# A change to a kernel

A Trainium2 kernel in Tile. Each change is traced through the code before it is run; then its result is given, and at the end why.

## The inputs

From the reference program:

~~~python
D_MODEL = 1024
BATCH = 1
SEQ = 256
DEPTH = 1
CONV_WIDTH = 512
CONV_KERNEL = 31
N_HEADS = 8
QK_NOPE_DIM = 64
QK_ROPE_DIM = 32
V_HEAD_DIM = 64
Q_LORA_RANK = 384
KV_LORA_RANK = 256
ROPE_THETA = 10000.0
Q_BLOCK = 128
QK_HEAD_DIM = QK_NOPE_DIM + QK_ROPE_DIM
MLA_WIDTH = N_HEADS * V_HEAD_DIM
D_FF = 2816
FFN_KERNEL = 3
N_BRANCHES = 2
NORM_EPS = 1e-6
IN_SPLITS = (2 * CONV_WIDTH, Q_LORA_RANK, KV_LORA_RANK, QK_ROPE_DIM, N_BRANCHES * D_MODEL)
D_IN = 2 * CONV_WIDTH + Q_LORA_RANK + KV_LORA_RANK + QK_ROPE_DIM + N_BRANCHES * D_MODEL
DEPTH_2 = 2
N_META = 16
N_MIXERS = 2
SB_HEADS = 16
SB_HEAD_DIM = D_MODEL // SB_HEADS
LRU_WIDTH = D_MODEL
LRU_BLOCKS = 8
LRU_BLOCK_DIM = LRU_WIDTH // LRU_BLOCKS
CONV_WIDTH_2 = 4
LRU_C = 8.0
D_FF_2 = 4 * D_MODEL
EPS = 1e-6
N_SB_LAYERS = (DEPTH_2 + 1) // 2
N_LRU_LAYERS = DEPTH_2 // 2
_drawn_inputs = setup_inputs
def setup_inputs(seed=0):
    out = dict(first_inputs(seed))
    for name, value in second_inputs(seed + 1).items():
        if name != "x":
            out[name + "_2"] = value
    return out
def setup_inputs(seed=0):
    import zlib
    import numpy as np
    out = dict(_drawn_inputs(seed))
    spreads = {}
    factors = {'norm1_g': 5.263,
     'conv_dw_b': 2.981,
     'conv_ln_g': 4.969,
     'conv_ln_b': 5.7,
     'b_conv_out': 3.214,
     'q_norm_g': 8.0,
     'kv_norm_g': 8.0,
     'norm2_g': 3.275,
     'ffn_dw_b': 3.198,
     'norm_mix_2': 3.075,
     'lru_conv_b_2': 24.9,
     'lru_b_rg_2': 124.831,
     'lru_b_ig_2': 29.64,
     'norm_final_2': 23.736,
     'norm_mlp_2': 4.487}
    for name, (base, spread) in spreads.items():
        noise = np.random.default_rng([zlib.crc32(name.encode()), seed]).standard_normal(out[name].shape)
        drawn = base * np.exp(spread * noise) if base else spread * noise
        out[name] = __import__('jax').numpy.asarray(drawn.astype(out[name].dtype))
    for name, factor in factors.items():
        out[name] = (out[name] * factor).astype(out[name].dtype)
    return out
~~~

## The kernel

This version passes the check below. Parts that the changes do not touch are left out, as marked.

~~~python
from collections import deque
from contextlib import ExitStack
import numpy as np
import concourse.bass as bass
import concourse.tile as tile
from concourse import mybir
F32 = mybir.dt.float32
F32R = mybir.dt.float32r
I32 = mybir.dt.int32
AF = mybir.ActivationFunctionType
ALU = mybir.AluOpType
AX = mybir.AxisListType
EVERYWHERE = {AF.Identity, AF.Copy, AF.Square, AF.Abs, AF.Relu}
PSUM = bass.MemoryType.PSUM
P = 128
D = 1024
S = 256
NM = 16
T = S + NM
KD = D // P
EPS = 1e-6
UB = 16
HB = 8
N_RAW = 3
N_SPLIT = 6
LOOK = 4
GELU_AT = 4
Y_AT = {4: (0,), 5: (1, 2), 6: (3, 4, 5), 7: (6, 7)}
REC_GATES = {5: (0, 1, 2), 6: (3, 4), 7: (5, 6)}
NATIVE = {"w_uq", "w_ukv"}
DMA_GATES = (0, 3, 5, 7, 9, 11, 13, 15)
NB = (3, 3, 2, 1, 5, 14)
WARM = 12
SCAN_N = 2
SCAN_AT = {2: (0, 1), 3: (2, 3), 4: (4, 5), 5: (6, 7)}
TAIL = 6
AHEAD = 1
ABREAST = 3
UP_ABREAST = 1
REC_ABREAST = 2
HEADS = 8
FF = 2816
NFF = FF // P
SB_HEADS = 16
NH2 = 4096 // P
MLA_SCALE = 96.0 ** -0.5
NEG = -1e30
VEC = {}
_off = 0
for _n, _c in (("norm1_g", 8), ("conv_dw_w", 4 * 31), ("conv_dw_b", 4), ("conv_ln_g", 4),
               ("conv_ln_b", 4), ("b_conv_out", 8), ("q_norm_g", 3), ("kv_norm_g", 2),
               ("norm2_g", 8), ("ffn_dw_w", 3 * 44), ("ffn_dw_b", 44), ("norm_f_g", 8),
               ("mix0", 8), ("mix1", 8), ("mlp0", 8), ("mlp1", 8), ("lru_conv_w", 32),
               ("lru_conv_b", 8), ("lru_b_rg", 8), ("lru_b_ig", 8), ("lru_lambda", 8),
               ):
    VEC[_n] = (_off, _c)
    _off += _c
NVEC = _off
CST = {}
_off = 0
for _n, _c in (("ident", 128), ("negtri", 128), ("comb", 128), ("mask", 288),
               ("freq", 1), ("phase", 1), ("turn", 1)):
    CST[_n] = (_off, _c)
    _off += _c
NCST = _off
def constants():
    c = np.zeros((P, NCST), np.float32)
    def put(name, a):
        o, n = CST[name]
        c[:, o:o + n] = a
    i = np.arange(P)
    put("ident", np.eye(P))
    put("negtri", -(i[:, None] >= i[None, :]).astype(np.float32))
    comb = np.zeros((P, P), np.float32)
    for r in range(64, 128):
        comb[r, 64 + (r % 32)] = 1.0
        comb[r, 96 + (r % 32)] = 1.0
    put("comb", comb)
    tri = np.where(i[:, None] >= i[None, :], NEG, 0.0)
    mask = np.zeros((P, 288))
    mask[:, 0:16] = tri[:, :16]
    mask[:, 16:144] = tri
    mask[:, 144:272] = tri
    put("mask", mask)
    inv = (1.0 / (np.float32(10000.0) ** (np.arange(0, 32, 2, dtype=np.float32) / np.float32(32)))).astype(np.float32)
    f = np.zeros(P, np.float32)
    ph = np.full(P, np.pi / 2, np.float32)
    for r in range(64, 128):
        f[r] = inv[r % 16]
    ph[96:112] = np.pi
    ph[112:128] = 0.0
    put("freq", f[:, None])
    put("phase", ph[:, None])
    put("turn", ph[:, None] / (2 * np.pi) - 0.01)
    return c
def cut(*sizes):
    edges = np.cumsum((0,) + sizes)
    assert edges[-1] == 8
    return [list(range(a, b)) for a, b in zip(edges, edges[1:])]
GROUPS = {
    "w_mla": cut(4, 1, 1, 1, 1), "w_co": cut(4, 1, 1, 1, 1), "w_out": cut(4, 1, 1, 1, 1),
    "w_down": cut(2, 1, 1, 1, 1, 1, 1), "sb_o": cut(5, 1, 1, 1), "down0": cut(2, 1, 1, 1, 1, 1, 1),
    "lru_out": cut(6, 1, 1),
}
def weight_plan():
    plan = []
    def cols(name, c0, nk):
        for k in range(nk):
            plan.append((name, k, c0))
    def cols_abreast(name, c0s, nk):
        for k in range(nk):
            for c0 in c0s:
                plan.append((name, k, c0))
    def groups(name, nk):
        for ms in GROUPS[name]:
            for k in range(nk):
                for m in ms:
                    plan.append((name, k, m * P))
    cols_abreast("w_a", [10 * P, 6 * P], 8)
    for c in range(1, 4):
        cols("w_a", (6 + 4 + c) * P, 8)
        cols("w_a", (6 + c) * P, 8)
    for m in range(6):
        cols("w_a", m * P, 8)
    for m in range(8):
        cols("w_uq", m * P, 3)
    for m in range(4):
        cols("w_ukv", m * P, 2)
    for k in range(2):
        for m in range(4):
            plan.append(("w_ukv", k, 512 + m * P))
    for m in range(16):
        cols("w_g", (14 + m) * P, 8)
    groups("w_mla", 4)
    groups("w_co", 4)
    groups("w_out", 8)
    cols_abreast("w_up", [(i % 2 * NFF + i // 2) * P for i in range(2 * UP_ABREAST)], 8)
    for j in range(UP_ABREAST, NFF):
        cols("w_up", j * P, 8)
        cols("w_up", FF + j * P, 8)
    groups("w_down", NFF)
    cols_abreast("sb_qkv", [s * D for s in range(3)], 8)
    for p in range(1, 8):
        for s in range(3):
            cols("sb_qkv", s * D + p * P, 8)
    groups("sb_o", 8)
    cols_abreast("up0", [m * P for m in range(ABREAST)], 8)
    for m in range(ABREAST, NH2):
        cols("up0", m * P, 8)
    groups("down0", NH2)
    cols_abreast("lru_in", [D + m * P for m in range(REC_ABREAST)], 8)
    for m in range(REC_ABREAST, 8):
        cols("lru_in", D + m * P, 8)
    for m in range(8):
        cols("lru_in", m * P, 8)
    groups("lru_out", 8)
    cols_abreast("up1", [m * P for m in range(ABREAST)], 8)
    for m in range(ABREAST, NH2):
        cols("up1", m * P, 8)
    for k in range(NH2):
        for m in range(8):
            plan.append(("down1", k, m * P))
    return plan
PLAN = weight_plan()
NBLK = len(PLAN)
NU = (NBLK + UB - 1) // UB
FAST = (2, 3, 5, 7, 8, 10, 12)
DOWN1 = next(i for i, e in enumerate(PLAN) if e[0] == "down1") // HB
def items():
    out = []
    for h in range(NBLK // HB):
        j, odd = divmod(h - DOWN1, 2)
        if h < DOWN1 or j not in FAST:
            out.append(("half", h))
        elif odd:
            out.extend((("m21", h), ("s12", h), ("s34", h)))
        else:
            out.append(("top", h))
    return out
ITEMS = items()
GATE0 = next(i for i, e in enumerate(PLAN) if e[0] == "w_g") // HB
BY_DMA = {GATE0 + m for m in DMA_GATES}
class Stream:
    def __init__(self, nc, w_ap, raw_pool, split_pool):
        self.nc, self.w = nc, w_ap
        self.raw_pool, self.split_pool = raw_pool, split_pool
        self.raw, self.half, self.done = {}, {}, {}
        self.n_dma = self.n_half = self.pos = 0
        self.nhalf = (NBLK + HB - 1) // HB
    def dma(self):
        u = self.n_dma
        if u >= NU:
            return
        t = self.raw_pool.tile([P, UB * P], F32, tag="raw", name=f"raw{u}")
        n = min(UB, NBLK - u * UB) * P
        step = n // 2 if u == 1 else n
        for o in range(0, n, step):
            self.nc.sync.dma_start(out=t[:, o:o + step], in_=self.w[u][:, o:o + step])
        self.raw[u] = t
        self.done[u] = 0
        self.n_dma += 1
    def dma_first(self):
        t = self.raw[0] = self.raw_pool.tile([P, UB * P], F32, tag="raw", name="raw0")
        self.done[0] = 0
        self.n_dma = 1
        for o in range(0, UB * P, 512):
            self.nc.sync.dma_start(out=t[:, o:o + 512], in_=self.w[0][:, o:o + 512])
            yield
    def parts(self, h, src, n, step):
        hi, lo = self.half[h]
        for q in range(0, n, step):
            r = slice(q, q + step)
            self.nc.scalar.copy(out=hi[:, r], in_=src[:, r])
            self.nc.vector.tensor_tensor(out=lo[:, r], in0=src[:, r], in1=hi[:, r].bitcast(F32),
                                         op=ALU.subtract)
    def first_part(self, raw, i):
        hi, lo = self.half[i // 2]
        r = slice(i % 2 * 512, i % 2 * 512 + 512)
        src = raw[:, i * 512:(i + 1) * 512]
        self.nc.scalar.copy(out=hi[:, r], in_=src)
        self.nc.vector.tensor_tensor(out=lo[:, r], in0=src, in1=hi[:, r].bitcast(F32), op=ALU.subtract)
    def native(self, h):
        return PLAN[h * HB][0] in NATIVE
    def source(self, h):
        per = UB // HB
        u = h // per
        while self.n_dma <= u:
            self.dma()
        o = (h % per) * HB * P
        return self.raw[u][:, o:o + HB * P]
    def sums(self, h):
        (m11, m12), (m21, m22) = ((x[:, 0:512], x[:, 512:1024]) for x in (self.source(h - 1), self.source(h)))
        t = self.sum_tile()
        for i, (x, y) in enumerate(((m21, m22), (m12, m22), (t[:, 0:512], m12), (t[:, 1024:1536], m11))):
            self.nc.vector.tensor_tensor(out=t[:, i * 512:(i + 1) * 512], in0=x, in1=y, op=ALU.add)
        return t
    def split(self):
# ... lines 238 to 247 left out
        else:
            hi = self.split_pool.tile([P, HB * P], F32R, tag="wh", name=f"wh{i}")
            lo = self.split_pool.tile([P, HB * P], F32R, tag="wl", name=f"wl{i}")
# ... lines 251 to 272 left out
    def refill(self):
        per = UB // HB
        while self.raw:
            u = min(self.raw)
            if self.done[u] < min(per, self.nhalf - u * per):
                break
            del self.raw[u]
            self.dma()
    def ahead(self, look=LOOK):
        self.refill()
        while self.n_half < self.pos // HB + look:
            if not self.split():
                break
    def take(self, key, n=1):
# ... lines 287 to 301 left out
def build(tc, wall, x_t, meta_t, pos, vec, cst, gw, g_fin, out):
    nc = tc.nc
    ctx = ExitStack()
    with ctx:
        ctx.enter_context(tc.manual_schedule(engines={mybir.EngineType.PE, mybir.EngineType.SP}))
        enter = ctx.enter_context
        raw_pool = enter(tc.tile_pool(name="raw", bufs=N_RAW))
        split_pool = enter(tc.tile_pool(name="split", bufs=N_SPLIT))
        one = enter(tc.tile_pool(name="one", bufs=1))
        row = enter(tc.tile_pool(name="row", bufs=1))
        tmp = enter(tc.tile_pool(name="tmp", bufs=2))
        ps = enter(tc.tile_pool(name="ps", bufs=1, space=PSUM))
        bg = deque()
        def psum(tag, bufs):
            return ps.tile([P, 512], F32, tag="ps", bufs=8, name="ps_" + tag)
        def mm_tile():
            return psum("mm", 3)
        def t272(tag, bufs=2, dt=F32):
            return tmp.tile([P, T], dt, tag=tag, bufs=bufs, name=tag)
        vec_t = one.tile([P, NVEC], F32, name="vec_t")
        cst_t = one.tile([P, NCST], F32, name="cst_t")
        xres = one.tile([P, KD, T], F32, name="xres")
        w = Stream(nc, wall, raw_pool, split_pool)
        def v(name, i=0, n=1):
            o, _ = VEC[name]
            return vec_t[:, o + i:o + i + n]
        def c(name):
            o, n = CST[name]
            return cst_t[:, o:o + n]
        ident = c("ident")
        ones = one.tile([P, P], F32, name="ones")
        ident_r = one.tile([P, P], F32R, name="ident_r")
        nones_r = one.tile([P, P], F32R, name="nones_r")
        ntri_r = one.tile([P, P], F32R, name="ntri_r")
        mask_r = one.tile([P, 288], F32R, name="mask_r")
        def tables(name):
            i = nc.scalar.preload_act_table_set(name)
            tc.stamp_issue_order_token(i.ins, "tables")
        def act(out, in_, func, **kw):
            i = nc.scalar.activation(out=out, in_=in_, func=func, **kw)
            if func not in EVERYWHERE:
                tc.stamp_issue_order_token(i.ins, "tables")
            return i
        def operand(tag, n=KD):
            h = one.tile([P, n, T], F32R, tag=tag + "h", name=tag + "h")
            l = one.tile([P, n, T], F32R, tag=tag + "l", name=tag + "l")
            return h, l
        def split(src, hi, lo):
            nc.scalar.copy(out=hi, in_=src)
            nc.vector.tensor_tensor(out=lo, in0=src, in1=hi.bitcast(F32), op=ALU.subtract)
        def split_v(src, hi, lo):
            nc.vector.tensor_copy(hi, src)
            nc.vector.tensor_tensor(out=lo, in0=src, in1=hi.bitcast(F32), op=ALU.subtract)
        def split_g(src, g, hi, lo):
            act(out=hi, in_=src, func=AF.Identity, scale=g)
            nc.vector.scalar_tensor_tensor(out=lo, in0=src, scalar=g, in1=hi.bitcast(F32),
                                           op0=ALU.mult, op1=ALU.subtract)
        def split_c(src, k, hi, lo):
            act(out=hi, in_=src, func=AF.Identity, scale=k)
            nc.vector.scalar_tensor_tensor(out=lo, in0=src, scalar=k, in1=hi.bitcast(F32),
                                           op0=ALU.mult, op1=ALU.subtract)
        def tt(out_, a, b, op=ALU.mult):
            return nc.vector.tensor_tensor(out=out_, in0=a, in1=b, op=op)
        def stt(out_, a, s, b, op0, op1):
            return nc.vector.scalar_tensor_tensor(out=out_, in0=a, scalar=s, in1=b, op0=op0, op1=op1)
        def mm(out_, lhsT, rhs, start, stop):
            nc.tensor.matmul(out=out_, lhsT=lhsT, rhs=rhs, start=start, stop=stop,
                             skip_group_check=True)
        def product(out_, key, x, start, stop):
            wh, wl = w.take(key)
            if wl is None:
                mm(out_, wh, x, start, stop)
                return
            xh, xl = x
            mm(out_, wh, xh, start, False)
            mm(out_, wl, xh, False, False)
            mm(out_, wh, xl, False, stop)
        def linear(name, col, xs, nk, out_, n_bg=0, look=LOOK):
            w.ahead(look)
            for k in range(nk):
                product(out_, (name, k, col), xs(k), k == 0, k == nk - 1)
            w.ahead(look)
            for _ in range(min(n_bg, len(bg))):
                bg.popleft()()
        def linears(name, cols, xs, nk, outs, look=LOOK):
            w.ahead(look)
            for k in range(nk):
                for col, out_ in zip(cols, outs):
                    product(out_, (name, k, col), xs(k), k == 0, k == nk - 1)
                w.ahead(look)
        def linear_groups(name, xs, nk, n, each, between=None):
            for ms in GROUPS[name]:
                outs = {m: mm_tile() for m in ms}
                w.ahead()
                for k in range(nk):
                    if between:
                        between(ms[0], k)
                    for m in ms:
                        product(outs[m][:, :n], (name, k, m * P), xs(k), k == 0, k == nk - 1)
                    if k % 2:
                        w.ahead()
                w.ahead()
                for m in ms:
                    each(m, outs[m][:, :n])
        def sq_acc(acc, src, first, scale=1.0):
            n = src.shape[-1]
            if first:
                act(out=acc, in_=src, func=AF.Square, scale=scale)
                return
            s = t272("sq")
            act(out=s[:, :n], in_=src, func=AF.Square, scale=scale)
            tt(acc, acc, s[:, :n], ALU.add)
        def rsqrt_row(total, dst, n_feat, bias=None):
            bias = eps_t if bias is None else bias
            r = t272("rt", 1)
            n = dst.shape[-1]
            act(out=r[:, :n], in_=total, func=AF.Ln, scale=1.0 / n_feat, bias=bias)
            act(out=dst, in_=r[:, :n], func=AF.Exp, scale=-0.5)
            q = t272("sq")
            act(out=r[:, :n], in_=total, func=AF.Identity, scale=1.0 / n_feat, bias=bias)
            i = act(out=q[:, :n], in_=dst, func=AF.Square)
            tc.stamp_issue_order_token(i.ins, "tables")
            stt(q[:, :n], q[:, :n], -0.5, r[:, :n], ALU.mult, ALU.mult)
            stt(dst, q[:, :n], 1.5, dst, ALU.add, ALU.mult)
        def rms_row(acc, dst, n_feat):
            n = dst.shape[-1]
            t = psum("tr", 2)
            mm(t[:, :n], ones, acc, True, True)
            rsqrt_row(t[:, :n], dst, n_feat)
        eps_t = one.tile([P, 1], F32, name="eps_t")
        eps2_t = one.tile([P, 1], F32, name="eps2_t")
        eps_ones = one.tile([P, P], F32, name="eps_ones")
        pos_i = one.tile([P, S], I32, name="pos_i")
        R = NM
        rstd = t272("rstd", 1)
        ah, al = operand("A")
        with tc.manual_schedule(), tc.tile_pool(name="pro", bufs=1) as pro:
            nc.scalar.dma_start(out=vec_t[:, 0:8], in_=vec[:, 0:8])
            first = w.dma_first()
            for k, _ in zip(range(0, KD, 2), first):
                nc.sync.dma_start(out=xres[:, k:k + 2, R:], in_=x_t[:, k:k + 2, :])
            w.dma()
            nc.sync.dma_start(out=vec_t[:, 8:], in_=vec[:, 8:])
            w.dma()
            nc.sync.dma_start(out=pos_i, in_=pos)
            nc.sync.dma_start(out=cst_t, in_=cst)
            nc.vector.memset(ones, 1.0)
            nc.vector.memset(eps_t, EPS)
            nc.gpsimd.memset(eps2_t, EPS * EPS)
            nc.gpsimd.memset(eps_ones, EPS)
            warm = psum("z", 2)
            for i in range(WARM):
                mm(warm[:, :P], ones, ones, True, True)
            tables("natural_log_exp_and_others")
            sq = [pro.tile([P, 2, S], F32, tag="sq%d" % k, name="sq%d" % k) for k in range(4)]
            def x_split(k):
                split_g(xres[:, k, R:], v("norm1_g", k), ah[:, k, :S], al[:, k, :S])
            w.split()
            raw0 = w.raw[0]
            w.split()
            for i in range(4):
                w.first_part(raw0, i)
                x_split(2 * i)
                x_split(2 * i + 1)
            w.split()
            for k in range(2):
                act(out=sq[k], in_=xres[:, 2 * k:2 * k + 2, R:], func=AF.Square)
            tt(sq[0], sq[0], sq[1], ALU.add)
            w.split()
            for k in range(2, 4):
                act(out=sq[k], in_=xres[:, 2 * k:2 * k + 2, R:], func=AF.Square)
            for k in range(2, 4):
                tt(sq[0], sq[0], sq[k], ALU.add)
            sq0 = t272("acc", 1)[:, :S]
            tt(sq0, sq[0][:, 0, :], sq[0][:, 1, :], ALU.add)
        def xa(k):
            return ah[:, k, :S], al[:, k, :S]
        b1 = ExitStack()
        ph = b1.enter_context(tc.tile_pool(name="ph", bufs=1))
        def pt(shape, name, dt=F32, bufs=1):
            return ph.tile(shape, dt, tag=name, name=name, bufs=bufs)
        upad = pt([P, 4, S + 30], "upad")
        cacc = pt([P, 4, S], "cacc")
        t1 = pt([P, 8, S], "t1")
        t2 = pt([P, 8, S], "t2")
        qp = pt([P, HEADS, S], "qp")
        kp = pt([P, HEADS, S], "kp")
        vt = pt([P, 2, 512], "vt")
        cs = pt([P, S], "cs")
        qc = pt([P, 5, S], "qc")
        if not {"w_uq", "w_ukv"} <= NATIVE:
            qh = pt([P, 5, S], "qh", F32R)
            ql = pt([P, 5, S], "ql", F32R)
        whalf = pt([P, 4 * 31], "whalf")
        nc.gpsimd.memset(upad, 0.0)
        ang = pt([P, S], "csq")
        rnd = pt([P, S], "kvr")
        def rope_factors():
            nc.vector.tensor_scalar(out=ang, in0=pos_i, scalar1=c("freq"), scalar2=None, op0=ALU.mult)
            nc.vector.tensor_scalar(out=rnd, in0=ang, scalar1=float(np.float32(1 / (2 * np.pi))),
                                    scalar2=c("turn"), op0=ALU.mult, op1=ALU.add)
            nc.vector.tensor_scalar(out=rnd, in0=rnd, scalar1=12582912.0, scalar2=-12582912.0,
                                    op0=ALU.add, op1=ALU.add)
            c1 = 6.28125
            c2 = float(np.float32(np.floor((2 * np.pi - c1) * 2 ** 21) / 2 ** 21))
            c3 = float(np.float32(2 * np.pi - c1 - c2))
            for cc in (c1, c2, c3):
                stt(ang, rnd, -cc, ang, ALU.mult, ALU.add)
            nc.vector.tensor_scalar(out=ang, in0=ang, scalar1=c("phase"), scalar2=None, op0=ALU.add)
            nc.vector.tensor_scalar(out=rnd, in0=ang, scalar1=3.1415925, scalar2=None, op0=ALU.is_gt)
            for cc in (c1, 2 * np.pi - c1):
                stt(ang, rnd, -cc, ang, ALU.mult, ALU.add)
            nc.vector.tensor_scalar(out=ang, in0=ang, scalar1=3.1415925, scalar2=-3.1415925,
                                    op0=ALU.min, op1=ALU.max)
            act(out=cs, in_=ang, func=AF.Sin)
        nc.vector.tensor_scalar(out=whalf, in0=v("conv_dw_w", 0, 124), scalar1=0.5, scalar2=None,
                                op0=ALU.mult)
        def paced(i):
            tc.stamp_issue_order_token(i.ins, "conv")
        def conv_tap(ch, j):
            wj = whalf[:, ch * 31 + j:ch * 31 + j + 1]
            if j == 0:
                act(out=cacc[:, ch, :], in_=upad[:, ch, 0:S], func=AF.Identity,
                                     scale=wj, bias=v("conv_dw_b", ch))
            else:
                paced(nc.vector.scalar_tensor_tensor(
                    out=cacc[:, ch, :], in0=upad[:, ch, j:j + S], scalar=wj, in1=cacc[:, ch, :],
                    op0=ALU.mult, op1=ALU.add))
        def glu(ch, tg, pv):
            stt(tg[:, :S], tg[:, :S], 1.0, pv[:, :S], ALU.add, ALU.mult)
            paced(tt(upad[:, ch, 15:15 + S], tg[:, :S], rstd[:, :S]))
            for j in range(31):
                bg.append(lambda ch=ch, j=j: conv_tap(ch, j))
        for ch in range(4):
            pg, pv = mm_tile(), mm_tile()
            if ch == 0:
                linears("w_a", [10 * P, 6 * P], xa, 8, [pg[:, :S], pv[:, :S]])
            else:
                linear("w_a", (10 + ch) * P, xa, 8, pg[:, :S], n_bg=NB[0])
            tg = t272("ta", 3)
            def gate(tg=tg, pg=pg):
                paced(tt(tg[:, :S], pg[:, :S], rstd[:, :S]))
                act(out=tg[:, :S], in_=tg[:, :S], func=AF.Tanh, scale=0.5)
            if ch == 0:
                held = (tg, pv, gate)
                continue
            if ch > 1:
                gate()
            linear("w_a", (6 + ch) * P, xa, 8, pv[:, :S], n_bg=NB[0])
            if ch == 1:
                t = psum("tr", 2)
                mm(t[:, :S], ones, sq0, True, True)
                rsqrt_row(t[:, :S], rstd[:, :S], D)
                tables("exp_and_others")
                held[2]()
                glu(0, held[0], held[1])
                gate()
            glu(ch, tg, pv)
        tables("trig_and_small")
        rope_factors()
        tables("natural_log_exp_and_others")
        ssq = [psum("tr", 2), psum("tr", 2)]
        sqs = []
        def add_sq(m):
            mm(ssq[int(m >= 3)][:, :S], ones, sqs[m][:, :S], m in (0, 3), m in (2, 4))
        for m in range(5):
            p_ = mm_tile()
            linear("w_a", m * P, xa, 8, p_[:, :S], n_bg=NB[1])
            g = v("q_norm_g", m) if m < 3 else v("kv_norm_g", m - 3)
            act(out=qc[:, m, :], in_=p_[:, :S], func=AF.Identity, scale=g)
            s_ = pt([P, S], "sqq", bufs=3)
            act(out=s_, in_=p_[:, :S], func=AF.Square)
            if m < 3 and "w_uq" not in NATIVE:
                split(qc[:, m, :], qh[:, m, :], ql[:, m, :])
            if m > 1:
                add_sq(m - 2)
            sqs.append(s_)
        kr_p = mm_tile()
        linear("w_a", 5 * P, xa, 8, kr_p[:, :S], n_bg=NB[1])
        csr = pt([P, S], "csr")
        tt(csr, cs, rstd[:, :S])
        krp = pt([P, S], "krp")
        tt(krp, kr_p[:, :S], csr)
        add_sq(3)
        add_sq(4)
        csq = pt([P, S], "csq")
        kvr = pt([P, S], "kvr")
        for t, n, dst in ((ssq[0], 384, csq), (ssq[1], 256, kvr)):
            q = t272("xn")
            tt(q[:, :S], t[:, :S], rstd[:, :S])
            tt(q[:, :S], q[:, :S], rstd[:, :S])
            rsqrt_row(q[:, :S], dst, n)
        tt(csq, csq, csr)
        tt(kvr, kvr, rstd[:, :S])
        for m in range(3, 5):
            tt(qc[:, m, :], qc[:, m, :], kvr)
            if "w_ukv" not in NATIVE:
                split(qc[:, m, :], qh[:, m, :], ql[:, m, :])
        def xq(k):
            return qc[:, k, :] if "w_uq" in NATIVE else (qh[:, k, :], ql[:, k, :])
        def xkv(k):
            return qc[:, 3 + k, :] if "w_ukv" in NATIVE else (qh[:, 3 + k, :], ql[:, 3 + k, :])
        tables("exp_and_others")
        for h in range(HEADS):
            p_ = mm_tile()
            linear("w_uq", h * P, xq, 3, p_[:, :S], n_bg=NB[2], look=N_SPLIT)
            paced(stt(qp[:, h, :], p_[:, :S], MLA_SCALE, csq, ALU.mult, ALU.mult))
        kr2 = psum("tr", 2)
        mm(kr2[:, :S], c("comb"), krp, True, True)
        nc.scalar.copy(out=kp[64:128, :, :], in_=kr2[64:128, None, :S].to_broadcast([64, HEADS, S]))
        for m in range(4):
            p_ = mm_tile()
            linear("w_ukv", m * P, xkv, 2, p_[:, :S], n_bg=NB[3], look=N_SPLIT)
            nc.scalar.copy(out=kp[0:64, 2 * m, :], in_=p_[0:64, :S])
            nc.scalar.copy(out=kp[0:64, 2 * m + 1, :], in_=p_[64:128, :S])
        pv2 = [mm_tile(), mm_tile()]
        for k in range(2):
            wh, wl = w.take("w_ukv", 4)
            for a in range(2):
                ra = slice(a * P, (a + 1) * P)
                if wl is None:
                    mm(pv2[a], xkv(k)[:, ra], wh, k == 0, k == 1)
                    continue
                xh, xl = xkv(k)
                mm(pv2[a], xh[:, ra], wh, k == 0, False)
                mm(pv2[a], xh[:, ra], wl, False, False)
                mm(pv2[a], xl[:, ra], wh, False, k == 1)
        for a in range(2):
            nc.scalar.copy(out=vt[:, a, :], in_=pv2[a])
        if "w_mla" in NATIVE:
            ob = pt([P, 4, S], "ob")
        else:
            bh, bl = pt([P, 4, S], "bh", F32R), pt([P, 4, S], "bl", F32R)
        def scores(h):
            z = psum("z", 2)
            for a in range(2):
                mm(z[:, a * S:(a + 1) * S], qp[:, h, a * P:(a + 1) * P], kp[:, h, :], True, True)
            nmx = tmp.tile([P, 2], F32, tag="nmx", name="nmx", bufs=2)
            nc.vector.tensor_reduce(out=nmx, in_=z.rearrange("p (a k) -> p a k", a=2), axis=AX.X,
                                    op=ALU.max, negate=True)
            sm = tmp.tile([P, 2], F32, tag="sm", name="sm", bufs=2)
            rs = tmp.tile([P, 2], F32, tag="rs", name="rs", bufs=2)
            e = pt([P, 2, S], "es", bufs=2)
            for a in range(2):
                act(out=e[:, a, :], in_=z[:, a * S:(a + 1) * S], func=AF.Exp, bias=nmx[:, a:a + 1],
                    accum_out=sm[:, a:a + 1])
            nc.vector.reciprocal(out=rs, in_=sm)
            for a in range(2):
                act(out=e[:, a, :], in_=e[:, a, :], func=AF.Identity, scale=rs[:, a:a + 1])
            return e
        def transposes(e):
            tr = psum("tr", 2)
            for kc in range(2):
                for a in range(2):
                    nc.tensor.transpose(tr[:, kc * S + a * P:kc * S + (a + 1) * P],
                                        e[:, a, kc * P:(kc + 1) * P], ident)
            pT = pt([P, 2, S], "pT", bufs=3)
            nc.scalar.copy(out=pT, in_=tr.rearrange("p (c q) -> p c q", c=2))
            return pT
        def pv_mla(hp):
            o = psum("o", 1)
            for kc in range(2):
                for e in range(2):
                    h = 2 * hp + e
                    mm(o[64 * e:64 * e + 64, :S], vt[:, kc, h * 64:(h + 1) * 64], pts[h][:, kc, :],
                       kc == 0, kc == 1)
            if "w_mla" in NATIVE:
                nc.scalar.copy(out=ob[:, hp, :], in_=o[:, :S])
            else:
                split(o[:, :S], bh[:, hp, :], bl[:, hp, :])
        usq = pt([P, 4, S + 30], "upad")[:, :, 0:S]
        def ln_mean():
            t = psum("tr", 2)
            for k in range(4):
                mm(t[:, :S], ones, cacc[:, k, :], k == 0, k == 3)
            mu = t272("mu", 1)
            act(out=mu[:, :S], in_=t[:, :S], func=AF.Identity, scale=1.0 / 512)
            tt(cacc, cacc, mu[:, None, :S].to_broadcast([P, 4, S]), ALU.subtract)
            act(out=usq, in_=cacc, func=AF.Square)
        def ln_rest():
            t = psum("tr", 2)
            for k in range(4):
                mm(t[:, :S], ones, usq[:, k, :], k == 0, k == 3)
            tables("natural_log_exp_and_others")
            r = t272("mu", 1)
            rsqrt_row(t[:, :S], r[:, :S], 512)
            tt(cacc, cacc, r[:, None, :S].to_broadcast([P, 4, S]))
            tables("silu_and_others")
            for k in range(4):
                act(out=cacc[:, k, :], in_=cacc[:, k, :], func=AF.Silu,
                    scale=v("conv_ln_g", k), bias=v("conv_ln_b", k))
            if "w_co" not in NATIVE:
                for k in range(4):
                    split(cacc[:, k, :], uh[:, k, :], ul[:, k, :])
        es, pts = {}, {}
        def gate_out(i):
            p_ = mm_tile()
            linear("w_g", (14 + i) * P, xa, 8, p_[:, :S], n_bg=NB[4], look=N_SPLIT)
            dst = t1[:, i, :] if i < 8 else t2[:, i - 8, :]
            paced(tt(dst, p_[:, :S], rstd[:, :S]))
            act(out=dst, in_=dst, func=AF.Tanh, scale=0.5)
        es[0] = scores(0)
        gate_out(0)
        for h in range(1, 8):
            es[h] = scores(h)
            if h % 2 and h > 1:
                pv_mla((h - 3) // 2)
            pts[h - 1] = transposes(es.pop(h - 1))
            gate_out(2 * h - 1)
            gate_out(2 * h)
        while bg:
            bg.popleft()()
        ln_mean()
        gate_out(15)
        pts[7] = transposes(es.pop(7))
        uh, ul = pt([P, 5, S], "qh", F32R), pt([P, 5, S], "ql", F32R)
        ln_rest()
        pv_mla(3)
        mh, ml = ph.tile([P, 8, S], F32R, tag="kp", name="mh"), ph.tile([P, 8, S], F32R, tag="qp", name="ml")
        def mla_each(m, p_):
            stt(t2[:, m, :], t2[:, m, :], 1.0, p_, ALU.add, ALU.mult)
        def co_each(m, p_):
            y = t272("xn")
            act(out=y[:, :S], in_=p_, func=AF.Identity, bias=v("b_conv_out", m))
            stt(y[:, :S], t1[:, m, :], 1.0, y[:, :S], ALU.add, ALU.mult)
            tt(t2[:, m, :], t2[:, m, :], y[:, :S], ALU.add)
            split_c(t2[:, m, :], 0.5, mh[:, m, :], ml[:, m, :])
        def out_each(m, p_):
            tt(xres[:, m, R:], xres[:, m, R:], p_, ALU.add)
            split_g(xres[:, m, R:], v("norm2_g", m), ah[:, m, :S], al[:, m, :S])
            sq_acc(acc[:, :S], xres[:, m, R:], m == 0)
        linear_groups("w_mla", (lambda k: ob[:, k, :]) if "w_mla" in NATIVE
                      else (lambda k: (bh[:, k, :], bl[:, k, :])), 4, S, mla_each)
        linear_groups("w_co", (lambda k: cacc[:, k, :]) if "w_co" in NATIVE
                      else (lambda k: (uh[:, k, :], ul[:, k, :])), 4, S, co_each)
        acc = t272("acc", 1)
        ah, al = operand("A")
        linear_groups("w_out", lambda k: (mh[:, k, :], ml[:, k, :]), 8, S, out_each)
        b1.close()
        tables("natural_log_exp_and_others")
        nc.scalar.copy(out=ident_r, in_=ident)
        act(out=nones_r, in_=ones, func=AF.Identity, scale=-1.0)
        nc.scalar.copy(out=ntri_r, in_=c("negtri"))
        nc.scalar.copy(out=mask_r, in_=c("mask"))
        nc.sync.dma_start(out=xres[:, :, 0:R], in_=meta_t)
        rstd = t272("rstd", 1)
        b2 = ExitStack()
        ph = b2.enter_context(tc.tile_pool(name="ph2", bufs=1))
        hh, hl = pt([P, NFF, S], "hh", F32R), pt([P, NFF, S], "hl", F32R)
        heads = [mm_tile() for _ in range(2 * UP_ABREAST)]
        linears("w_up", [(i % 2 * NFF + i // 2) * P for i in range(2 * UP_ABREAST)], xa, 8,
                [p_[:, :S] for p_ in heads])
        rms_row(acc[:, :S], rstd[:, :S], D)
        tables("silu_and_others")
        for j in range(NFF):
            ts_ = []
            for half in range(2):
                i = half * NFF + j
                if heads:
                    p_ = heads.pop(0)
                else:
                    p_ = mm_tile()
                    linear("w_up", i * P, xa, 8, p_[:, :S])
                q = t272("xn")
                tt(q[:, :S], p_[:, :S], rstd[:, :S])
                t = t272("tb" if half else "ta", 2 if half else 3)
                act(out=t[:, :S], in_=q[:, :S], func=AF.Identity,
                    scale=v("ffn_dw_w", 44 + i), bias=v("ffn_dw_b", i))
                stt(t[:, 1:S], q[:, 0:S - 1], v("ffn_dw_w", i), t[:, 1:S], ALU.mult, ALU.add)
                stt(t[:, 0:S - 1], q[:, 1:S], v("ffn_dw_w", 88 + i), t[:, 0:S - 1], ALU.mult, ALU.add)
                ts_.append(t)
                if half == 0:
                    act(out=t[:, :S], in_=t[:, :S], func=AF.Silu)
            tt(ts_[0][:, :S], ts_[0][:, :S], ts_[1][:, :S])
            split(ts_[0][:, :S], hh[:, j, :S], hl[:, j, :S])
        gg = one.tile([P, 8], F32, name="gg")
        tt(gg, v("norm_f_g", 0, 8), v("mix0", 0, 8))
        ah, al = operand("A")
        acc1 = t272("acc", 1)
        nc.gpsimd.memset(acc1[:, :R], 8.0 * (1.0 - EPS))
        acc2 = t272("acc2", 1)
        for m in range(8):
            split_g(xres[:, m, :R], v("mix0", m), ah[:, m, :R], al[:, m, :R])
# ... lines 785 to 790 left out
        def ffn_each(m, p_):
            xm = xres[:, m, R:]
            tt(xm, xm, p_, ALU.add)
            split_g(xm, gg[:, m:m + 1], ah[:, m, R:], al[:, m, R:])
            sq_acc(acc1[:, R:], xm, m == 0)
            sq_acc(acc2[:, R:], xm, m == 0, scale=v("norm_f_g", m))
        linear_groups("w_down", lambda k: (hh[:, k, :S], hl[:, k, :S]), NFF, S, ffn_each)
        b2.close()
        tables("natural_log_exp_and_others")
        r1 = row.tile([P, T], F32, tag="r1", name="r1")
        fac = row.tile([P, T], F32, tag="fac", name="fac")
        def first_rows():
            t = psum("tr", 2)
            mm(t[:, :T], ones, acc2, True, False)
            mm(t[:, :T], eps_ones, acc1, False, True)
            rsqrt_row(t[:, :T], fac, D, bias=eps2_t)
            t = psum("tr", 2)
            mm(t[:, :S], ones, acc1[:, R:], True, True)
            rsqrt_row(t[:, :S], r1[:, R:], D)
        for m in range(8):
            bg.append(lambda m=m: stt(xres[:, m, R:], xres[:, m, R:], v("norm_f_g", m), r1[:, R:],
                                      ALU.mult, ALU.mult))
        b3 = ExitStack()
        ph = b3.enter_context(tc.tile_pool(name="ph3", bufs=1))
        bh, bl = pt([P, KD, T], "bh", F32R), pt([P, KD, T], "bl", F32R)
        def xat(k):
            return ah[:, k, :], al[:, k, :]
        NZ = 432
# ... lines 819 to 840 left out
        def stage_z(p):
# ... lines 842 to 861 left out
            for e in range(2):
                z = zs[e]
                ab = pt([P, NZ], "ab", bufs=2)
                act(out=ab, in_=z[:, :NZ], func=AF.Abs)
                act(out=ab, in_=ab, func=AF.Exp, scale=-1.0)
                act(out=ab, in_=ab, func=AF.Ln, bias=1.0)
                stt(ab, z[:, :NZ], 0.0, ab, ALU.max, ALU.add)
# ... lines 869 to 878 left out
        def stage_a(p):
            for e in range(2):
                z, sh, sl, s2 = st.pop(("z", 2 * p + e))
                for s_ in (sh, sl):
                    mm(z[:, :NZ], ntri_r, s_, False, False)
                    mm(z[:, C0 + 128:C1], nones_r, s_[:, C1:NZ], False, False)
                mm(z[:, 144:NZ].rearrange("p (g c) -> p g c", c=144)[:, :, 128:144], nones_r,
                   s2[:, None, :].to_broadcast([P, 2, NM]), False, True)
                wt = pt([P, NZ], "wt", bufs=4)
                act(out=wt, in_=z[:, :NZ], func=AF.Exp)
                st["w", 2 * p + e] = wt
        def stage_o(p):
            vv = st.pop(("v", p))
            o = psum("o", 1)
            wts = [st.pop(("w", 2 * p + e)) for e in range(2)]
            rows = [slice(64 * e, 64 * e + 64) for e in range(2)]
            for rr, wt in zip(rows, wts):
                mm(o[rr, :T], vv[:, 0, rr], wt[:, C0:C1], True, False)
            for rr, wt in zip(rows, wts):
                mm(o[rr, 128:T], vv[:, 1, rr], wt[:, C1:NZ], False, False)
            for rr, wt in zip(rows, wts):
                mm(o[rr, 256:T], vv[:, 2, rr], wt[:, 0:NM], False, True)
            split(o[:, :T], bh[:, p, :], bl[:, p, :])
# ... lines 902 to 915 left out
        def residual(m, p_, g, n0=0):
            xm = xres[:, m, n0:]
            tt(xm, xm, p_[:, :T - n0], ALU.add)
            split_g(xm, g, ah[:, m, n0:], al[:, m, n0:])
            sq_acc(acc[:, n0:], xm, m == 0)
        def last_heads(m, k):
            if m == 0 and k == 2:
                stage_a(7)
            if m == 0 and k == 6:
                stage_o(7)
        linear_groups("sb_o", lambda k: (bh[:, k, :], bl[:, k, :]), 8, T,
                      lambda m, p_: residual(m, p_, v("mlp0", m)), last_heads)
        b3.close()
        def mlp_up(tag, n0, row_fn, place=None):
# ... lines 930 to 932 left out
                def place(m, r):
                    s = t272("tb")
                    act(out=s[:, :n], in_=r, func=AF.Square)
                    split(s[:, :n], hh[:, m, :], hl[:, m, :])
            else:
                hh = hl = None
            def xin(k):
                return ah[:, k, n0:], al[:, k, n0:]
# ... lines 941 to 953 left out
        def recip_row(total, dst):
            nc.vector.tensor_scalar(out=dst, in0=total, scalar1=1.0 / D, scalar2=EPS,
                                    op0=ALU.mult, op1=ALU.add)
            nc.vector.reciprocal(out=dst, in_=dst)
        lam8 = one.tile([P, 8], F32, name="lam8")
        lam16 = one.tile([P, 8], F32, name="lam16")
        l1, l2, l3 = (one.tile([P, 8], F32, name="l%d" % i) for i in range(3))
        act(out=l1, in_=v("lru_lambda", 0, 8), func=AF.Abs)
        act(out=l1, in_=l1, func=AF.Exp, scale=-1.0)
        nc.vector.tensor_scalar(out=l2, in0=l1, scalar1=2.0, scalar2=None, op0=ALU.add)
        nc.vector.reciprocal(out=l2, in_=l2)
# ... lines 965 to 977 left out
        ph = b5.enter_context(tc.tile_pool(name="ph5", bufs=1))
        r2 = row.tile([P, T], F32, tag="r2", name="r2")
        def mlp_row():
            t = psum("tr", 2)
            mm(t[:, :T], ones, acc, True, True)
            recip_row(t[:, :T], r2)
# ... lines 984 to 986 left out
        def down_each(m, p_):
            y = t272("xn")
            tt(y, p_, r2)
            residual(m, y, v("mix1", m))
        linear_groups("down0", lambda k: (hh[:, k, :], hl[:, k, :]), NH2, T, down_each)
        b5.close()
        b4 = ExitStack()
        ph = b4.enter_context(tc.tile_pool(name="ph4", bufs=1))
        fac = row.tile([P, T], F32, tag="fac", name="fac")
# ... lines 996 to 1002 left out
        def rec(m):
# ... lines 1004 to 1011 left out
            u = pt([P, T], "u", bufs=5)
            act(out=u, in_=rp[:, 3:], func=AF.Identity,
                                 scale=v("lru_conv_w", 24 + m), bias=v("lru_conv_b", m))
            for j in range(3):
                stt(u, rp[:, j:j + T], v("lru_conv_w", 8 * j + m), u, ALU.mult, ALU.add)
            us[m] = u
        def xat2(k):
            return ah[:, k, :], al[:, k, :]
        def gates(m):
            u = us.pop(m)
            res = []
            for e, b in enumerate(("lru_b_rg", "lru_b_ig")):
                z = psum("z", 2)
                mm(z[:, :T], gw_t[:, m, e, :], u, True, True)
                g = t272("tb") if e else qd[:, m, :]
                act(out=g, in_=z[:, :T], func=AF.Sigmoid, bias=v(b, m))
                res.append(g)
            r, i_ = res
            act(out=th[:, m, :], in_=r, func=AF.Tanh, scale=lam8[:, m:m + 1])
            tt(iu[:, m, :], i_, u)
        def gate_in(m):
            p_ = mm_tile()
            linear("lru_in", m * P, lambda k: (ah[:, k, R:], al[:, k, R:]), 8, p_[:, :S])
            tt(gt[:, m, :], p_[:, :S], fac[:, R:])
        heads = [mm_tile() for _ in range(REC_ABREAST)]
# ... lines 1037 to 1044 left out
        def decay(m):
            act(out=qd[:, m, :], in_=qd[:, m, :], func=AF.Exp, scale=lam16[:, m:m + 1])
        def scan(m):
            if m % SCAN_N == 0:
                r = slice(m, m + SCAN_N)
                stt(th[:, r, :], qd[:, r, :], 1.0, th[:, r, :], ALU.add, ALU.mult)
                tt(iu[:, r, :], iu[:, r, :], th[:, r, :])
            nc.vector.tensor_tensor_scan(out=iu[:, m, :], data0=qd[:, m, :], data1=iu[:, m, :],
                                         initial=0.0, op0=ALU.mult, op1=ALU.add)
        def gelu(m):
            act(out=gt[:, m, :], in_=gt[:, m, :], func=AF.Gelu_apprx_tanh)
        for m in range(8):
# ... lines 1057 to 1059 left out
            if m == 1:
                tables("sqrt_and_others")
                act(out=th, in_=th, func=AF.Sqrt, scale=-1.0)
                tables("exp_and_others")
                for i in range(8):
# ... lines 1065 to 1078 left out
        acc = t272("acc", 1)
        linear_groups("lru_out", lambda k: (bh[:, k, :], bl[:, k, :]), 8, S,
                      lambda m, p_: residual(m, p_, v("mlp1", m), R))
        b4.close()
        b6 = ExitStack()
        ph = b6.enter_context(tc.tile_pool(name="ph6", bufs=1))
        r2t = tmp.tile([P, 2], F32, tag="r2t", name="r2t", bufs=1)
        def token_rows():
            t = psum("tr", 2)
            for a in range(2):
                mm(t[:, a:a + 1], acc[:, R + a * P:R + (a + 1) * P], ones[:, 0:1], a == 0, a == 1)
            recip_row(t[:, 0:2], r2t)
        first, n = [], 0
        for j in range(NH2 // 2):
            first.append(n)
            n += 7 * P if j in FAST else 4 * P
        hh, hl = pt([P, n], "hh", F32R), pt([P, n], "hl", F32R)
        hold = []
        def place(m, r):
            j, odd = divmod(m, 2)
            if j not in FAST:
                o = slice(first[j] + odd * S, first[j] + odd * S + S)
                s = t272("tb")
# ... lines 1102 to 1104 left out
            r = r.rearrange("p (a n) -> p a n", n=P)
            if not odd:
                hold.append(pt([P, D], "wide").rearrange("p (i n) -> p i n", n=P))
                act(out=hold[0][:, 0:2, :], in_=r, func=AF.Square)
                return
# ... lines 1110 to 1120 left out
        xt = one.tile([P, KD, T], F32, tag="Ah", name="xt").rearrange("p k t -> p (k t)")[:, :2 * D]
# ... lines 1122 to 1129 left out
        w.sum_tile = lambda: one.tile([P, KD, T], F32, tag="Al", name="sums").rearrange("p k t -> p (k t)")
# ... lines 1131 to 1134 left out
        def triple(o, xs, ws, key, stop):
            (xh, xl), (wh, wl) = xs, ws
            mm(o, xh, wh, key not in began, False)
            mm(o, xh, wl, False, False)
            mm(o, xl, wh, False, stop)
            began.add(key)
        def cols(ws, c0, n):
            return ws[0][:, c0:c0 + n], ws[1][:, c0:c0 + n]
        def tokens(j, i):
            o = slice(first[j] + i * P, first[j] + i * P + P)
            return hh[:, o], hl[:, o]
        last = {}
        def bank(a, c0, n):
            if (a, c0) in last:
                return last[a, c0][:, :n]
            f, o = divmod(c0, 512)
            return outs[a][f][:, o:o + n]
        def down_product(k, ws, a, c0, n):
            j, odd = divmod(k, 2)
            triple(bank(a, c0, n), tokens(j, 2 * odd + a), cols(ws, c0, n), (a, c0 if (a, c0) in last else c0 // 512), k == NH2 - 1)
# ... lines 1155 to 1169 left out
        sums = tmp.tile([P, 2, 4], F32, tag="sums", name="sums", bufs=1)
        rs = tmp.tile([P, 2], F32, tag="rs2", name="rs2", bufs=1)
# ... lines 1172 to 1188 left out
        def finish(a, i):
            c0, n = pieces[a][i]
            xm = xt[:, a, c0:c0 + n]
            stt(xm, bank(a, c0, n), r2t[:, a:a + 1], xm, ALU.mult, ALU.add)
            sq = pt([P, 512], "sqt")
            act(out=sq[:, :n], in_=xm, func=AF.Square, accum_out=sums[:, a, i:i + 1])
            tt(gx[:, a, c0:c0 + n], xm, g_t[:, c0:c0 + n])
        def store(a):
            s = tmp.tile([P, 1], F32, tag="nmx", name="total", bufs=2)
            nc.vector.tensor_reduce(out=s, in_=sums[:, a, :len(pieces[a])], axis=AX.X, op=ALU.add)
            act(out=rs[:, a:a + 1], in_=s, func=AF.Sqrt, scale=1.0 / D, bias=eps_t)
            nc.vector.reciprocal(out=rs[:, a:a + 1], in_=rs[:, a:a + 1])
            for i, (c0, n) in enumerate(pieces[a]):
                g = gx[:, a, c0:c0 + n]
                if i == 1:
                    act(out=g, in_=g, func=AF.Identity, scale=rs[:, a:a + 1])
                else:
                    nc.vector.tensor_scalar(out=g, in0=g, scalar1=rs[:, a:a + 1], scalar2=None, op0=ALU.mult)
# ... lines 1207 to 1223 left out
        gx = one.tile([P, KD, T], F32, tag="Al", name="gx").rearrange("p k t -> p (k t)")[:, :2 * D]
# ... lines 1225 to 1236 left out
def kernel(**inputs):
# ... lines 1238 to 1264 left out
    def put(name, arr):
        o, n = VEC[name]
        vecs[:, o:o + n] = arr.reshape(n, P).T
# ... lines 1268 to 1287 left out
    args = [nc.dram_tensor(n, x.shape, mybir.dt.from_np(x.dtype), kind="ExternalInput").ap()
            for n, x in arrays.items()]
    o = nc.dram_tensor("out_t", (S, D), F32, kind="ExternalOutput").ap()
# ... lines 1291 to 1295 left out
~~~

## The check

Each version is built for the chip and then run in the instruction-level simulator with its race detector on. The run must end, and the outputs must be finite and agree with the reference within bounds. A version can fail by a data race, a semaphore race, a deadlock, NaN or inf, wrong values, a read of memory that it has not written, or a refusal by the build. The simulator fills memory that was never written with NaN and refuses most reads of bytes that still belong to an earlier tile. Tile gives a tile its slot at its first write; tiles of one tag take their slots in the order in which the code first writes them, while other ready work may be reordered; a deadlock over slots is found when the kernel is built.

## Change 1, to the kernel above

~~~diff
--- before.py
+++ after.py
@@ -29,7 +29,8 @@
 REC_GATES = {5: (0, 1, 2), 6: (3, 4), 7: (5, 6)}
 NATIVE = {"w_uq", "w_ukv"}
 DMA_GATES = (0, 3, 5, 7, 9, 11, 13, 15)
-NB = (3, 3, 2, 1, 5, 14)
+NB = (3, 3, 2, 1, 6)
+WIDE_TAPS = (27, 28, 29, 30)
 WARM = 12
 SCAN_N = 2
 SCAN_AT = {2: (0, 1), 3: (2, 3), 4: (4, 5), 5: (6, 7)}
@@ -531,7 +532,14 @@
             stt(tg[:, :S], tg[:, :S], 1.0, pv[:, :S], ALU.add, ALU.mult)
             paced(tt(upad[:, ch, 15:15 + S], tg[:, :S], rstd[:, :S]))
             for j in range(31):
-                bg.append(lambda ch=ch, j=j: conv_tap(ch, j))
+                if j not in WIDE_TAPS:
+                    bg.append(lambda ch=ch, j=j: conv_tap(ch, j))
+        def conv_wide(n):
+            pr, j = pt([P, 5, S], ("qh", "ql")[n % 2]), WIDE_TAPS[n]
+            for ch in range(4):
+                act(out=pr[:, ch, :], in_=upad[:, ch, j:j + S], func=AF.Identity,
+                    scale=whalf[:, ch * 31 + j:ch * 31 + j + 1])
+            paced(tt(cacc, cacc, pr[:, :4, :], ALU.add))
         for ch in range(4):
             pg, pv = mm_tile(), mm_tile()
             if ch == 0:
@@ -606,6 +614,8 @@
             p_ = mm_tile()
             linear("w_uq", h * P, xq, 3, p_[:, :S], n_bg=NB[2], look=N_SPLIT)
             paced(stt(qp[:, h, :], p_[:, :S], MLA_SCALE, csq, ALU.mult, ALU.mult))
+            if h % 2:
+                conv_wide(h // 2)
         kr2 = psum("tr", 2)
         mm(kr2[:, :S], c("comb"), krp, True, True)
         nc.scalar.copy(out=kp[64:128, :, :], in_=kr2[64:128, None, :S].to_broadcast([64, HEADS, S]))
~~~

### Trace

1. The diff, hunk by hunk.
 - Constants: `NB` goes from six entries to five, with `NB[4]` going from 5 to 6 and the 14 dropped. `WIDE_TAPS = (27, 28, 29, 30)` is new.
 - `glu`: taps in `WIDE_TAPS` no longer enter `bg`, so each channel appends 27 closures instead of 31.
 - `conv_wide(n)`: allocates `pr`, a [P, 5, 256] F32 tile under tag "qh" or "ql" of `ph`. It writes four channels by ScalarE from `upad[:, ch, j:j + S]` and adds them on VectorE into the whole of `cacc` [P, 4, 256].
 - `w_uq` loop: `conv_wide(h // 2)` is called after h = 1, 3, 5, 7.

2. `NB` indices. The printed lines use `NB[0]` to `NB[4]`: 3 in the channel loop, 3 in the q/kv loop and for `kr_p`, 2 in `w_uq`, 1 in `w_ukv`, and 6 in `gate_out`. `NB[5]` occurs in no printed line; a use in left-out code cannot be settled here.

3. Tags "qh" and "ql". `NATIVE = {"w_uq", "w_ukv"}`, so `if not {"w_uq", "w_ukv"} <= NATIVE:` is false and no early `qh`/`ql` tile exists. The tags are used later by `uh, ul = pt([P, 5, S], "qh", F32R), pt([P, 5, S], "ql", F32R)`, at the same 5 × 256 × 4 = 5120 bytes per partition, so the slots already belonged to the pool.
 With `bufs=1`, n = 0 and n = 2 share "qh", while 1 and 3 share "ql". Could a slot wait form a cycle? The only reader of each `pr` is its `tt(cacc, cacc, pr[:, :4, :], ALU.add)`, issued before the next tile of that tag is written. `uh` and `ul` are first written in `ln_rest`, after all four calls. The release does not depend on a later writer of the tag, so the suspicion closes.

4. Operands of `conv_wide`. `pr[:, ch, :]` is [P, 256]. `upad` has 286 columns, and j = 30 reads columns 30 to 285, so the last read is in bounds. `upad` is zeroed by `nc.gpsimd.memset(upad, 0.0)`, and columns 15 to 270 are filled by `glu` for all four channels before the `w_uq` loop. The scale `whalf[:, ch * 31 + j:ch * 31 + j + 1]` reaches column 123 of 124, and `whalf` is written in full before the channel loop. `AF.Identity` with a [P, 1] scale is a ScalarE form that the Trainium skill describes as scale and bias before the function. Channel 4 of `pr` is never written, and `pr[:, :4, :]` leaves it out. The `tt` has both inputs in SBUF starting at partition 0, hence in the same quadrant.

5. Who writes `cacc` before the first `conv_wide`? The first writer of each channel is tap 0: `act(out=cacc[:, ch, :], in_=upad[:, ch, 0:S], ... bias=v("conv_dw_b", ch))`, an overwrite. It sits in `bg`, at position 27·ch of the queue: positions 0, 27, 54 and 81. `linear` pops `min(n_bg, len(bg))` closures after its products. The pops are counted by hand:
 - ch = 0 runs `linears`, which has no background pops, and then `continue`.
 - ch = 1: two `linear` calls with n_bg = 3, but `bg` is empty because `glu(0, held[0], held[1])` runs after both. Pops: 0. Afterwards `glu(0)` and `glu(1)` leave 54 entries.
 - ch = 2: 3 + 3 = 6 popped. `glu(2)` appends 27.
 - ch = 3: 6 more, total 12. `glu(3)` appends 27, for 108 in all.
 - Five q/kv `linear` calls at 3: total 27. Channel 0 has exactly finished its 27 taps.
 - `kr_p` at 3: total 30, so channel 1 has taps 0, 1 and 2.
 - `w_uq` h = 0: total 32. h = 1: total 34, so channel 1 has taps 0 to 6.
 At that point `conv_wide(0)` is called. Positions 54 and 81 have not been popped, so nothing has written `cacc[:, 2, :]` or `cacc[:, 3, :]`.

6. Could another line have initialised these channels? `cacc = pt([P, 4, S], "cacc")` only names a tile; the memset covers `upad` alone. No other printed line before the `w_uq` loop writes `cacc`. Every statement from the `upad` memset to this loop is printed, and the `bg` closures here are only conv taps. `Stream.split` and `take`, partly left out, are never given `cacc`.
 Could reordering by the scheduler help? The tap-0 act of channel 2 is traced later than the wide add, and Tile tracks the read and write overlap in that order. The act must therefore follow the add's read and write of `cacc[:, 2, :]`; it cannot move ahead.

7. The remaining calls. h = 3 has 38 popped, h = 5 has 42 and h = 7 has 46. All are below 54, so channels 2 and 3 have no base value in any of the four calls. Each wide add reads `cacc` channels 2 and 3, half of the 4096 bytes per partition, without a proper base.
 After `w_ukv` four more pops give 50. `gate_out(0)` pops 6, giving 56, and only then runs channel 2's tap 0. That act overwrites the bytes, discarding all four wide taps; channel 3 is overwritten later the same way. For channels 0 and 1 the addition order is harmless, since their tap 0 runs at positions 0 and 27, before the first wide call.

8. How the fault shows. The read at h = 1 is of bytes that no instruction has written under this tile. Those addresses are either NaN-filled or could hold bytes of an earlier tile, for example of the closed `pro` pool, whose tiles of 4 × 2048 bytes were released before `ph` opened. In both cases it is a read of memory never written by this tile. If the run went on regardless, the later tap-0 overwrite would erase any NaN from channels 2 and 3 and leave finite values without taps 27 to 30. Those values would enter `ln_mean`, the layer norm and `w_co`, giving wrong results as a second consequence.

9. Other neighbours. `paced` stamps the wide add in the "conv" order, among the taps and the `qp` writes; nothing in that order waits on a later pop. With `NB[4]` = 6, the 58 closures left after `w_ukv` drain in ten `gate_out` calls, and `while bg:` covers any rest before `ln_mean`. These places close.

10. Ranking. The fault certain on every schedule is the add into `cacc` channels 2 and 3 while only 34 of the 55 pops needed to reach channel 2's first write have run. It is met first, as a read of unwritten memory. NaN on the way or wrong values after the lost taps would be later forms of the same fault. The forecast is a failure through a read of memory that was never written.

Verdict before the run: it reads memory that it has not written, or goes out of bounds (chance of passing: 3 in 100).

### Result

The version read memory that it had not written, or went out of bounds.

~~~text
RuntimeError: Attempt to read data for sbuf tensor cacc_194 (id: 40) accessed memory that's potentially conflicting with
  - sq3_134 (line 457, 
~~~

## Trying a fix

Steps 5 and 7 found it: `cacc_194` is read by the wide add before channels 2 and 3 have tap 0; `sq3_134` (line 457) is step 8's earlier `pro` tile. The message is cut there. Running tap 0 inside `glu` supplies the base and keeps the wide calls in place.

~~~diff
--- before.py
+++ after.py
@@ -532,5 +532,6 @@
             stt(tg[:, :S], tg[:, :S], 1.0, pv[:, :S], ALU.add, ALU.mult)
             paced(tt(upad[:, ch, 15:15 + S], tg[:, :S], rstd[:, :S]))
-            for j in range(31):
+            conv_tap(ch, 0)
+            for j in range(1, 31):
                 if j not in WIDE_TAPS:
                     bg.append(lambda ch=ch, j=j: conv_tap(ch, j))
~~~

All four `glu` calls precede the `w_uq` loop, so every channel of `cacc` is written before the first wide add, and nothing later overwrites it. The queue holds 4 × 26 = 104 taps: 50 pops by the end of `w_ukv`, then 54 in nine `gate_out` calls. No tile is added. The run got past the build, so a missing `NB[5]` is unlikely. The remaining risks are the earlier slot of `cacc` and a hidden ordering fault. Chance of passing: 90 in 100.

The patched version passed the check.

The passing run confirms that an early tap 0 gives the first wide add its base, though the patched version was not run on a chip. The patch cures the fault and keeps all four wide calls where change 1 put them. It gives up only the place of tap 0 in `bg`: four ScalarE writes are now issued inside `glu`, and the taps left in `bg` come up sooner. The passing run also settles `NB[5]`: the tuple has five entries, so any line that used that index would have stopped the build, left-out lines included. The printed code shows no other place to mend.

## Why change 1 failed

The deciding rule is the check's: most reads of bytes that still belong to an earlier tile are refused, the wide add's among them. In the kernel before change 1 each tap touched one channel, and that channel's tap 0 stood ahead of its other taps in the queue.

A chip would be harmed too (not run): by the code's own order, channels 2 and 3 lose taps 27 to 30 when tap 0 later overwrites them.

The trace in hindsight. The forecast was right, and for the real cause. Step 5 decided it, and its counts hold, as do those of steps 7 and 9. The result settles step 8's open choice between NaN fill and an earlier tile in favour of the earlier tile, from the pool that step 8 offered as its example. Step 2 left a use of `NB[5]` in unseen lines open, which the passing run of the patch closes, and step 6 set aside the left-out parts of `split` and `take`; neither changed the verdict. The lost taps of step 8, a consequence of the same fault, are absent from the patched version.

To carry over. When per-slice work queued in the background is partly replaced by one instruction over all slices, count the pops up to its first call and check that every slice's initial overwrite has already been issued.
